# A change to a kernel

A Trainium2 kernel in Tile. Each change is traced through the code before it is run; then its result is given, and at the end why.

## The inputs

From the reference program:

~~~python
D_MODEL = 1024
BATCH = 1
SEQ = 512
DEPTH = 2
CHUNK = 64
N_META = 16
Q_BLOCK = 128
PAD = Q_BLOCK - N_META
N_A_LAYERS = DEPTH // 2
N_B_LAYERS = DEPTH - N_A_LAYERS
RMS_EPS = 1e-6
GN_EPS = 1e-5
ROPE_THETA = 10000.0
MASK_VALUE = -1e30
RET_HEADS = 4
RET_QK_DIM = D_MODEL // RET_HEADS
RET_V_DIM = 2 * D_MODEL // RET_HEADS
RET_IN = 2 * RET_HEADS * RET_QK_DIM + 2 * RET_HEADS * RET_V_DIM
MLA_HEADS = 8
MLA_NOPE = 128
MLA_ROPE = 64
MLA_V = 128
MLA_Q_RANK = 768
MLA_KV_RANK = 512
FFN_HIDDEN = ((8 * D_MODEL + 3 * 256 - 1) // (3 * 256)) * 256
kernel_name = "yoco_retention_mla_meta_chunk_causal_trunk"
_drawn_inputs = setup_inputs
def setup_inputs(seed: int = 0) -> dict:
    key = jax.random.key(seed)
    ks = jax.random.split(key, 24)
    f32 = jnp.float32
    res = (2 * DEPTH) ** -0.5
    def w(k, shape, fan_in, scale=1.0):
        return jax.random.normal(k, shape, f32) * (fan_in ** -0.5) * scale
    def gain(k, shape):
        return 1.0 + 0.02 * jax.random.normal(k, shape, f32)
    return {
        "x": jax.random.normal(ks[0], (BATCH, SEQ, D_MODEL), f32),
        "meta": jax.random.normal(ks[1], (N_META, D_MODEL), f32),
        "norm_mix_g": gain(ks[2], (DEPTH, D_MODEL)),
        "norm_ffn_g": gain(ks[3], (DEPTH, D_MODEL)),
        "ret_w_in": w(ks[4], (N_A_LAYERS, D_MODEL, RET_IN), D_MODEL),
        "ret_gn_g": gain(ks[5], (N_A_LAYERS, RET_HEADS * RET_V_DIM)),
        "ret_w_o": w(ks[6], (N_A_LAYERS, RET_HEADS * RET_V_DIM, D_MODEL), RET_HEADS * RET_V_DIM, res),
        "mla_norm_kv_g": gain(ks[7], (D_MODEL,)),
        "mla_w_kv_a": w(ks[8], (D_MODEL, MLA_KV_RANK + MLA_ROPE), D_MODEL),
        "mla_kv_a_norm_g": gain(ks[9], (MLA_KV_RANK,)),
        "mla_w_kv_b": w(ks[10], (MLA_KV_RANK, MLA_HEADS * (MLA_NOPE + MLA_V)), MLA_KV_RANK),
        "mla_w_q_a": w(ks[11], (N_B_LAYERS, D_MODEL, MLA_Q_RANK), D_MODEL),
        "mla_q_a_norm_g": gain(ks[12], (N_B_LAYERS, MLA_Q_RANK)),
        "mla_w_q_b": w(ks[13], (N_B_LAYERS, MLA_Q_RANK, MLA_HEADS * (MLA_NOPE + MLA_ROPE)), MLA_Q_RANK),
        "mla_w_o": w(ks[14], (N_B_LAYERS, MLA_HEADS * MLA_V, D_MODEL), MLA_HEADS * MLA_V, res),
        "ffn_w1": w(ks[15], (DEPTH, D_MODEL, FFN_HIDDEN), D_MODEL),
        "ffn_w3": w(ks[16], (DEPTH, D_MODEL, FFN_HIDDEN), D_MODEL),
        "ffn_w2": w(ks[17], (DEPTH, FFN_HIDDEN, D_MODEL), FFN_HIDDEN, res),
        "final_g": gain(ks[18], (D_MODEL,)),
    }
def setup_inputs(seed=0):
    import zlib
    import numpy as np
    out = dict(_drawn_inputs(seed))
    spreads = {}
    factors = {'norm_mix_g': 4.311,
     'norm_ffn_g': 5.255,
     'ret_gn_g': 8.0,
     'mla_norm_kv_g': 8.0,
     'mla_kv_a_norm_g': 8.0,
     'mla_q_a_norm_g': 8.0,
     'final_g': 2.907}
    for name, (base, spread) in spreads.items():
        noise = np.random.default_rng([zlib.crc32(name.encode()), seed]).standard_normal(out[name].shape)
        drawn = base * np.exp(spread * noise) if base else spread * noise
        out[name] = __import__('jax').numpy.asarray(drawn.astype(out[name].dtype))
    for name, factor in factors.items():
        out[name] = (out[name] * factor).astype(out[name].dtype)
    return out
~~~

## The kernel

This version passes the check below. Parts that the changes do not touch are left out, as marked.

~~~python
from contextlib import ExitStack
from functools import partial
import numpy as np
import concourse.bacc as bacc
import concourse.bass as bass
import concourse.tile as tile
from concourse import mybir
from concourse.bass_utils import run_bass_kernel_spmd
F32 = mybir.dt.float32
F32R = mybir.dt.float32r
BF16 = mybir.dt.bfloat16
AF = mybir.ActivationFunctionType
ALU = mybir.AluOpType
AX = mybir.AxisListType
PSUM = bass.MemoryType.PSUM
P = 128
D = 1024
KD = D // P
SEQ = 512
META = 16
T = SEQ + META
HT = T // 2
CHUNK = 64
RH = 4
RDV = 512
MH = 8
NOPE = 128
ROPE = 64
QRANK = 768
KVRANK = 512
HID = 2816
KH = HID // P
XOFF = 144
TW = XOFF + SEQ
RMS_EPS = 1e-6
GN_EPS = 1e-5
MASK = -1e30
WC = 1024
RING = 3
EW = 4 * HT
RET_SLOTS = 45
MLA_SLOTS = 53
PARTS = (3, 3, 3, 2)
Q1, Q2, Q3, Q7, Q6, Q5, Q4 = range(7)
GAINS = {"mix0": (0, 8), "ffn0": (8, 8), "kv": (16, 8), "mix1": (24, 8), "ffn1": (32, 8),
         "final": (40, 8), "kva": (48, 4), "qa": (52, 6), "gn": (58, 16)}
NG = 74
FILL = ((0, 0, 2, 1, 2), (2, 0, 2, 0, 1), (1, 0, 2, 2, 1), (1, 0, 1, 1, 2),
        (0, 1, 1, 1, 2), (1, 1, 1, 1, 2), (0, 1, 2, 2, 2), (0, 1, 0, 2, 2))
def drain(steps):
    for _ in steps:
        pass
class Filler:
    def __init__(self, work):
        self.work = work
    def step(self):
        while self.work:
            first = next(iter(self.work))
            try:
                return next(self.work[first])
            except StopIteration:
                del self.work[first]
    def steps(self, n):
        for _ in range(n):
            self.step()
    def until(self, name):
        while name in self.work:
            first = next(iter(self.work))
            drain(self.work.pop(first))
class Head:
    def __init__(self, k, n, kn, v, vi, qn, qr, krh, krl):
        self.k, self.nc = k, k.nc
        self.kn, self.v, self.vi, self.qn, self.qr, self.krh, self.krl = kn, v, vi, qn, qr, krh, krl
        self.p = [None] * 4
        self.pm = k.meta_p[n % 2]
    def scores(self, i):
        nc = self.nc
        scale = (NOPE + ROPE) ** -0.5
        kn, qn = self.kn, self.qn
        qs = slice(i * P, (i + 1) * P)
        nk = META + P * (i + 1)
        ps = self.k.ps()
        spans = [(0, max(nk, 256))] if nk <= 512 else [(0, HT), (HT, HT)]
# ... lines 84 to 98 left out
        mx = self.k.small.tile([P, 4], F32, tag="mx", name=self.k.name("mx"))
# ... lines 100 to 103 left out
        nc.vector.tensor_scalar(out=p[:, :nk], in0=p[:, :nk], scalar1=mx[:, 3:4], scalar2=None, op0=ALU.mult)
    def weights(self, i):
        k, nc, p = self.k, self.nc, self.p[i]
        qs = slice(i * P, (i + 1) * P)
        if i == 0:
            self.ph, self.pl = ([k.wide(F32R)[:, : 2 * SEQ].rearrange("p (j q) -> p j q", j=2) for _ in range(2)]
                                for _ in range(2))
            for z in (self.ph, self.pl):
                nc.vector.memset(z[1].bitcast(F32)[:, 1, 256:384], 0.0)
        pt = k.ps()
        for j in range(i + 1):
            nc.tensor.transpose(pt[:, j * P : (j + 1) * P], p[:, META + j * P : META + (j + 1) * P], k.ident)
        nc.tensor.transpose(pt[:META, 512 : 512 + P], p[:, :META], k.ident)
        ptv = pt[:, : (i + 1) * P].rearrange("p (j q) -> p j q", q=P)
        for j in range(0, i + 1, 2):
            js = slice(0, min(2, i + 1 - j))
            k.split(self.ph[j // 2][:, js, qs], self.pl[j // 2][:, js, qs], ptv[:, j : min(j + 2, i + 1)])
        k.stacked(self.pm[:, qs], pt[:META, 512 : 512 + P], 64)
    def values(self):
        k, nc = self.k, self.nc
        po = k.ps()
        c = slice(self.vi * P, (self.vi + 1) * P)
        for j in range(4):
            vh, vl = (u[:, c] for u in self.v[j])
            q0 = min(j, 2) * P
            ph, pl = (z[j // 2][:, j % 2, q0:] for z in (self.ph, self.pl))
            for t, (x, y) in enumerate(((vh, ph), (vh, pl), (vl, ph))):
                nc.tensor.matmul(po[:, q0:SEQ], x, y, start=j == 0 and t == 0, stop=False)
        nc.tensor.matmul(po[:, :SEQ], self.v[4][:, c], self.pm[:, :SEQ], start=False, stop=True)
        hi, lo = k.slot(F32R), k.slot(F32R)
        k.split(hi[:, :SEQ], lo[:, :SEQ], po[:, :SEQ])
        return hi, lo
class Quad:
    def __init__(self, k, src, size):
        self.k, self.src, self.n, self.f = k, src, size * P, {}
    def part(self, j):
        return self.src[:, j * self.n : (j + 1) * self.n]
    def mid(self, c1):
        pass
    def act(self):
        pass
    def fin(self, c2):
        pass
class Up(Quad):
    def __init__(self, k, src, size, m, x, hid, w):
        super().__init__(k, src, size)
        self.m, self.x, self.hid, self.w = m, x, hid, w
    def xs(self):
        return self.x
    def two(self, z):
        return z[:, : 2 * self.w].rearrange("p (h c) -> p h c", h=2)
    def mid(self, c1):
        self.t = self.k.temp()
        self.k.tt(self.two(self.t), c1, self.two(self.k.r), ALU.mult)
    def act(self):
        t = self.t[:, : 2 * self.w]
        self.k.nc.scalar.activation(out=t, in_=t, func=AF.Silu)
    def fin(self, c2):
        k, n = self.k, 2 * self.w
        u = self.k.temp()
        k.tt(self.two(u), c2, self.two(self.t), ALU.mult)
        if self.m % 2 == 0:
            k.vv = k.wide()[:, : 2 * n].rearrange("p (i c) -> p i c", i=2)
        k.tt(k.vv[:, self.m % 2], u[:, :n], k.acc[:, :n], ALU.mult)
        if self.m % 2:
            self.hid.append(k.vv)
class Down(Quad):
    def __init__(self, k, src, size, o, ops, first, done, full):
        super().__init__(k, src, size)
        self.o, self.ops, self.first, self.done, self.full = o, ops, first, done, full
    def xs(self):
        return [self.ops[j] for j in range(self.first, self.first + self.n // P)]
    def h(self, i):
        z = self.k.h[2 * self.o + i]
        return (z if self.full else z[:, META:]).rearrange("p (h c) -> p h c", h=2)
    def add(self, i, c, op):
        k, h = self.k, self.h(i)
        k.tt(h, *((c, h) if op == ALU.add else (h, c)), op)
        if self.done and not self.full:
            m = 2 * self.o + i
            k.square_add(k.acc[:, :SEQ], k.h[m][:, META:], m == 0)
    def mid(self, c1):
        self.add(0, c1, ALU.add)
    def fin(self, c2):
        self.add(1, c2, ALU.subtract)
class Kernel:
    def __init__(self, ctx, tc, a):
        self.tc, self.nc, self.a = tc, tc.nc, a
        nc = self.nc
        self.cp = ctx.enter_context(tc.tile_pool(name="const", bufs=1))
        self.small = ctx.enter_context(tc.tile_pool(name="small", bufs=6))
        self.tp = ctx.enter_context(tc.tile_pool(name="temps", bufs=4))
        self.open = {}
        self.n = 0
    def name(self, s):
        self.n += 1
        return f"{s}_{self.n}"
    def pool(self, name, side="left", bufs=1, space=None):
        kw = {"space": space} if space else {}
        self.n += 1
        c = self.tc.tile_pool(name=f"{name}{self.n}", bufs=bufs, side=side, reuse_waits="tile", **kw)
        self.open[name] = c
        return c.__enter__()
    def shut(self, *names):
        for n in names:
            self.open.pop(n).__exit__(None, None, None)
    def slot(self, dtype=F32, pool=None):
        return (pool or self.sp).tile([P, T], dtype, tag="slot", name=self.name("s"))
    def temp(self):
        return self.tp.tile([P, T], F32, tag="tmp", name=self.name("t"))
    def wide(self, dtype=F32):
        return self.tp.tile([P, EW], dtype, tag="wide", name=self.name("e"))
    def bank(self):
        return self.pp.tile([P, 512], F32, tag="bk", name=self.name("bk"))
    def ps(self):
        return self.pp.tile([P, 1024], F32, tag="ps", name=self.name("ps"))
    def const(self, shape, dtype=F32, name=None, src=None, eng=None):
        t = self.cp.tile(shape, dtype, tag=name, name=name)
        if src is not None:
            (eng or self.nc.gpsimd).dma_start(out=t, in_=src)
        return t
    @staticmethod
    def halves(ps):
        return ps.rearrange("p (h c) -> p h c", h=2)[:, :, :HT]
    @staticmethod
    def two(x):
        return x.rearrange("p (h c) -> p h c", h=2)
    def view(self, ps, full):
        return self.halves(ps) if full else ps[:, :SEQ]
    def cols(self, x, full):
        return self.two(x[:, :T]) if full else x[:, :SEQ]
    def tt(self, out, a, b, op):
        self.nc.vector.tensor_tensor(out=out, in0=a, in1=b, op=op)
    def split(self, hi, lo, src):
        self.nc.scalar.copy(out=hi, in_=src)
        self.tt(lo, src, hi.bitcast(F32), ALU.subtract)
    def stacked(self, dst, src, lo_at):
        hi_at = 96 - lo_at
        self.nc.scalar.copy(out=dst[:META], in_=src)
        self.tt(dst[lo_at : lo_at + META], src, dst[:META].bitcast(F32), ALU.subtract)
        self.nc.scalar.copy(out=dst[hi_at : hi_at + META], in_=src)
    def split_scaled(self, hi, lo, src, scale):
        self.nc.scalar.activation(out=hi, in_=src, func=AF.Copy, scale=scale)
        self.nc.vector.scalar_tensor_tensor(
            out=lo, in0=src, scalar=scale, in1=hi.bitcast(F32), op0=ALU.mult, op1=ALU.subtract)
    def raw(self):
        return self.wp.tile([P, WC], F32, tag="raw", name=self.name("raw"))
    def ring(self):
        return [self.wp.tile([P, WC], F32R, tag=t, name=self.name(t)) for t in ("whi", "wlo")]
    def weights(self, src, n=WC):
        raw, hi, lo = (z[:, :n] for z in (self.raw(), *self.ring()))
        self.nc.sync.dma_start(out=raw, in_=src)
        self.split(hi, lo, raw)
        return hi, lo
    def mm(self, ps, w, x, first, last, full):
        mm = self.nc.tensor.matmul
        for i, (p, q) in enumerate(((0, 0), (0, 1), (1, 0))):
            s, e = first and i == 0, last and i == 2
            if full:
                for h in range(2):
                    mm(ps[:, h * 512 : h * 512 + HT], w[p], x[q][:, h * HT : (h + 1) * HT], start=s, stop=e)
            else:
                mm(ps[:, :SEQ], w[p], x[q], start=s, stop=e)
    def gemm(self, src, m0, nm, x, full, chunk_k=8, evac=None, mid=None, mid_at=0):
        nk = len(x)
        for m in range(m0, m0 + nm):
            ps = self.ps()
            for k0 in range(0, nk, chunk_k):
                k1 = min(nk, k0 + chunk_k)
                hi, lo = self.weights(src[m][:, k0 * P : k1 * P], (k1 - k0) * P)
                for k in range(k0, k1):
                    c = slice((k - k0) * P, (k - k0 + 1) * P)
                    self.mm(ps, (hi[:, c], lo[:, c]), self.pair(x[k], full), k == 0, k == nk - 1, full)
            if mid and m == m0 + mid_at:
                mid()
            evac(m, ps)
            yield
    def pair(self, x, full):
        n = T if full else SEQ
        return x[0][:, :n], x[1][:, :n]
    def square_add(self, acc, x, first):
        if first:
            self.nc.scalar.activation(out=acc, in_=x, func=AF.Square)
        else:
            t = self.temp()
            tv = t[:, : acc.shape[-1]]
            self.nc.scalar.activation(out=tv, in_=x, func=AF.Square)
            self.tt(acc, acc, tv, ALU.add)
    def parted(self, acc, full):
        n = T if full else SEQ
        hi, lo = self.slot(F32R), self.slot(F32R)
        self.split(hi[:, :n], lo[:, :n], acc[:, :n])
        return hi, lo
    def colsum(self, acc, full):
        ps = self.ps()
        n, w = (T, HT) if full else (SEQ, SEQ)
        one, acc = (self.ones_r, acc) if isinstance(acc, tuple) else (self.ones, (acc,))
        for i, z in enumerate(acc):
            for h in range(n // w):
                self.nc.tensor.matmul(ps[:, h * 512 : h * 512 + w], one, z[:, h * w : (h + 1) * w],
                                      start=i == 0, stop=i == len(acc) - 1)
        return ps
    def rstd(self, r, acc, n, eps, full):
        self.root(r, self.colsum(acc, full), n, eps, full)
    def root(self, r, ps, n, eps, full):
        rv = self.cols(r, full)
        self.nc.scalar.activation(out=rv, in_=self.view(ps, full), func=AF.Sqrt, scale=1.0 / n, bias=eps)
        w = T if full else SEQ
        self.nc.vector.reciprocal(out=r[:, :w], in_=r[:, :w])
    def g(self, name, i):
        o = GAINS[name][0] + i
        return self.gains[:, o : o + 1]
    def run(self):
# ... lines 317 to 323 left out
        self.eps_rms = self.const([P, 1], name="eps_rms")
# ... lines 325 to 327 left out
        self.acc = self.const([P, T], name="acc")
        self.r = self.const([P, T], name="r")
        self.wp = self.pool("wp", bufs=RING)
        self.yp = self.pool("yp", "right", 8)
        self.metas("rm", KD)
        self.pp = self.pool("pp", bufs=4, space=PSUM)
        self.sp = self.pool("sp", bufs=RET_SLOTS)
        self.retention()
        self.shut("pp", "yp")
        self.ffn(0, True)
        self.metas("mm", 4)
        self.pp = self.pool("pp", bufs=4, space=PSUM)
        self.sp = self.pool("sp", bufs=MLA_SLOTS)
        self.mla()
        self.shut("pp", "sp", "mm")
        self.wx = self.pool("wx")
        self.xp = self.pool("xp", bufs=4)
        for k in range(KD):
            self.prep_ffn(1, k)
        self.ffn(1, False)
        self.shut("wp")
    def metas(self, name, n):
        pool = self.pool(name)
        make = lambda t, shape: pool.tile(shape, F32R, tag=t, name=self.name(t))
        self.meta_v = [make(f"meta_v{i}", [80, RDV]) for i in range(2)]
        self.meta_p = [make(f"meta_p{i}", [80, T]) for i in range(2)]
        self.xm = make("xm", [P, n, 48])
        for z in self.meta_v + self.meta_p + [self.xm]:
            self.nc.vector.memset(z.bitcast(F32), 0.0)
    def prep(self, k, name, acc, full):
        v = self.h[k] if full else self.h[k][:, META:]
        n = T if full else SEQ
        hi, lo = self.slot(F32R), self.slot(F32R)
        self.split_scaled(hi[:, :n], lo[:, :n], v, self.g(name, k))
        if acc is not None:
            self.square_add(acc[:, :n], v, k == 0)
        return hi, lo
    def prep_ffn(self, layer, k):
        full = layer == 0
        n = T if full else SEQ
        v = self.h[k] if full else self.h[k][:, META:]
        if k == 0:
            self.x = []
        if k % 2 == 0:
            self.vv = self.wide()[:, : 2 * n].rearrange("p (i c) -> p i c", i=2)
        self.nc.scalar.activation(out=self.vv[:, k % 2], in_=v, func=AF.Copy, scale=self.g(f"ffn{layer}", k))
        self.square_add(self.acc[:, :n], v, k == 0)
        if k % 2:
            self.x.extend(self.operands(self.xp, self.vv, n // 2))
    def prep_mla(self, k):
        if k == 0:
            self.x, self.xq = [], []
        self.x.append(self.prep(k, "kv", self.acc, True))
        self.xq.append(self.prep(k, "mix1", None, False))
    def retention(self):
        nc, a = self.nc, self.a
        src = (a["w_k"][0], a["w_k"][1], a["w_q"][0])
        w = []
        for i in range(3):
            z = [self.raw(), *self.ring()]
            w.append([[t[:, h * 512 : (h + 1) * 512] for t in z] for h in range(2)])
        (nc.gpsimd).dma_start(out=self.h[0], in_=a["xT"][:, 0])
        for z, y in zip(w, src):
# ... lines 391 to 401 left out
        x = []
        acc = self.slot()
        for k in range(KD):
            c = slice(k % 4 * P, (k % 4 + 1) * P)
            x.append(self.prep(k, "mix0", None, True))
            for ps, z in zip(pk + pq, w):
                raw, hi, lo = z[k // 4]
                self.split(hi[:, c], lo[:, c], raw[:, c])
                self.mm(ps, (hi[:, c], lo[:, c]), x[k], k == 0, k == KD - 1, True)
            self.square_add(acc, self.h[k], k == 0)
        ct, st = self.slot(), self.slot()
        nc.gpsimd.dma_start(out=ct, in_=a["trig"][:, 0])
        nc.gpsimd.dma_start(out=st, in_=a["trig"][:, 1])
        drain(self.gemm(a["w_q"], 1, 1, x, True, evac=lambda m, ps: pq.append(ps)))
        k, q = self.rotate(pk, ct, st), self.rotate(pq, ct, st)
        values = self.ret_values(0, x)
# ... lines 418 to 420 left out
        ps = self.colsum(acc, True)
# ... lines 422 to 427 left out
        for lo, hi, n in ((0, 4, P), (4, 5, META)):
# ... lines 429 to 432 left out
        project = None
# ... lines 434 to 459 left out
            def silu_gate(m, ps):
                t = self.temp()
                self.tt(self.two(t), self.halves(ps), self.two(r), ALU.mult)
                s = self.slot()
                nc.scalar.activation(out=s, in_=t, func=AF.Silu)
                gate.append(s)
# ... lines 466 to 472 left out
        self.wx = self.pool("wx")
        self.xp = self.pool("xp", bufs=4)
# ... lines 475 to 485 left out
    def meta_tiles(self, x):
        for k, z in enumerate(x):
            for i in range(2):
                self.nc.scalar.copy(out=self.xm[:, k, 32 * i : 32 * i + META], in_=z[i].bitcast(F32)[:, :META])
    def token_rows(self, x, xm, w, j, out):
        mm = self.nc.tensor.matmul
        ps = self.ps()
# ... lines 493 to 507 left out
        self.nc.scalar.copy(out=t, in_=ps[32:48, :256])
# ... lines 509 to 561 left out
        mm = self.nc.tensor.matmul
# ... lines 563 to 626 left out
    def operands(self, pool, vv, w):
        xp = pool.tile([P, 7, 2, HT], F32R, tag="xp", name=self.name("xp"))
        tm = self.wide()[:, : 4 * w].rearrange("p (j c) -> p j c", j=4)
        (b11, b12), (b21, b22) = ((vv[:, i, :w], vv[:, i, w : 2 * w]) for i in range(2))
        t7, t6, t5, t4 = (tm[:, q - Q7] for q in (Q7, Q6, Q5, Q4))
        for q, z in ((slice(Q1, Q3), vv[:, :, :w]), (Q3, b22)):
            self.split(xp[:, q, 0, :w], xp[:, q, 1, :w], z)
        self.tt(t5, b11, b12, ALU.subtract)
        self.tt(t6, b22, t5, ALU.add)
        self.tt(t7, b22, b12, ALU.subtract)
        self.tt(t4, t6, b21, ALU.subtract)
        yield xp
        self.split(xp[:, Q7:, 0, :w], xp[:, Q7:, 1, :w], tm)
    def quads(self, seq, w, start, hidden):
# ... lines 641 to 643 left out
        def load1(q):
            q.r1 = f3(q, self.raw())
            nc.sync.dma_start(out=q.r1, in_=q.src[:, : 2 * q.n].rearrange("p (j c) -> p j c", j=2))
        def load3(q):
            q.r3 = f3(q, self.wx.tile([P, WC], F32, tag="raw3", name=self.name("raw3"), bufs=2))
            nc.sync.dma_start(out=q.r3[:, 0], in_=q.part(1))
        def load2(q):
            q.r2 = f3(q, self.raw())
            nc.sync.dma_start(out=q.r2[:, 1], in_=q.part(2))
        def load4(q):
            q.r4 = self.wx.tile([P, WC // 2], F32, tag="raw4", name=self.name("raw4"))[:, : q.n]
            nc.sync.dma_start(out=q.r4, in_=q.part(3))
        def add1(q):
            nc.gpsimd.dma_start(out=q.r1[:, 1], in_=q.part(3), accum_op=ALU.add)
        def add3(q):
            nc.gpsimd.dma_start(out=q.r3[:, 0], in_=q.part(0), accum_op=ALU.add)
        def sum2(q):
            nc.vector.scalar_tensor_tensor(out=q.r2[:, 0], in0=q.r1[:, 0], scalar=-1.0, in1=q.r1[:, 1],
                                           op0=ALU.mult, op1=ALU.subtract)
        def sum4(q):
            self.tt(q.r3[:, 1], q.r2[:, 1], q.r2[:, 0], ALU.subtract)
        def group(q, raw, *names):
            hi, lo = (f3(q, z) for z in self.ring())
            self.split(hi, lo, raw)
            for j, p in enumerate(names):
                q.f[p] = hi[:, j], lo[:, j]
        def group4(q):
            hi, lo = (self.wx.tile([P, WC // 2], F32R, tag=t, name=self.name(t))[:, : q.n] for t in ("whi4", "wlo4"))
            self.split(hi, lo, q.r4)
            q.f[Q4] = hi, lo
        def product(q, bank, p, first):
            wt = q.f[p]
            for k, xp in enumerate(q.xs()):
                cs = slice(k * P, (k + 1) * P)
                for i, (u, v) in enumerate(((0, 0), (0, 1), (1, 0))):
                    nc.tensor.matmul(q.ps[:, bank, :w], wt[u][:, cs], xp[:, p, v, :w], start=first and k == 0 and i == 0,
                                     stop=False, skip_group_check=True)
        def copy(q, to, of):
            nc.scalar.copy(out=q.ps[:, to, :w], in_=q.ps[:, of, :w])
        def begin():
            a, b = seq[:2]
            load1(a)
            load3(a)
            load2(a)
            add1(a)
            add3(a)
            load4(a)
            load1(b)
            load3(b)
            add1(b)
            add3(b)
            sum2(a)
            group(a, a.r1, Q1, Q5)
            load2(b)
            sum4(a)
        def combine(q):
            self.tt(q.ps[:, 1::2, :w], q.ps[:, 1:3, :w], q.q5[:, None, :].to_broadcast([P, 2, w]), ALU.add)
        def period(i):
            q, nxt, far = (seq[j] if j < len(seq) else None for j in range(i, i + 3))
            prev = seq[i - 1] if i else None
            if q:
                q.ps = self.pp4[i % 2]
                product(q, 0, Q1, True)
                group(q, q.r2, Q6, Q2)
                if far:
                    load1(far)
                copy(q, 1, 0)
            if prev:
                group4(prev)
                if q:
                    load4(q)
                hidden(i)
                product(prev, 2, Q7, False)
                product(prev, 1, Q3, False)
                combine(prev)
                prev.mid(prev.ps[:, 0:2, :w])
            if nxt:
                sum2(nxt)
            if q:
                group(q, q.r3, Q7, Q3)
                if far:
                    add1(far)
                    load3(far)
                if nxt:
                    sum4(nxt)
                product(q, 3, Q5, True)
                if i == 0:
                    start()
                q.q5 = self.temp()[:, :w]
                nc.scalar.copy(out=q.q5, in_=q.ps[:, 3, :w])
            if nxt:
                group(nxt, nxt.r1, Q1, Q5)
                if far:
                    load2(far)
            if q:
                product(q, 1, Q6, False)
                copy(q, 2, 1)
            if prev:
                prev.act()
                product(prev, 2, Q4, False)
                prev.fin(prev.ps[:, 2:4, :w])
            if far:
                add3(far)
            if q:
                product(q, 0, Q2, False)
        begin()
        n0 = len(bb.instructions)
        for i in range(len(seq) + 1):
            period(i)
        behind = {}
        for j, ins in enumerate(bb.instructions):
            if j >= n0 and ins.engine in behind:
                self.tc.add_manual_dep(ins, behind[ins.engine], mybir.DependencyInfo(
                    mybir.DependencyClass.NoSync, mybir.DependencyReason.DATA), reason="order")
            behind[ins.engine] = ins.name
    def ffn(self, layer, full):
        nc, a = self.nc, self.a
        pool = self.pool("bk", bufs=1, space=PSUM)
        self.pp4 = [pool.tile([P, 4, 512], F32, tag=f"b{i}", name=f"b{i}_{layer}") for i in range(2)]
        w = HT if full else SEQ // 2
        n = 2 * w
        for z in self.pp4:
            for j in (1, 2):
                nc.tensor.matmul(z[:, j, :w], self.ones_r, self.x[0][:, 0, 0, :w], start=True, stop=False,
                                 skip_group_check=True)
        self.hp = self.pool("hp", "right", 3)
        x, r, acc = self.x, self.r, self.acc[:, :n]
        two = lambda z: z[:, :n].rearrange("p (h c) -> p h c", h=2)
        def root(bank):
            for h in range(2):
                c = slice(h * w, (h + 1) * w)
                nc.tensor.matmul(bank[:, :w], self.ones, acc[:, c], start=True, stop=True)
                nc.scalar.activation(out=r[:, c], in_=bank[:, :w], func=AF.Sqrt, scale=1.0 / D, bias=self.eps_rms[:, 0:1])
            nc.vector.reciprocal(out=r[:, :n], in_=r[:, :n])
        def start():
            root(self.pp4[1][:, 3])
            nc.scalar.activation(out=acc, in_=r[:, :n], func=AF.Copy, scale=-1.0)
        hid, ops, seq, room = [], [], [], []
        m = 0
        for part, size in enumerate(PARTS):
            end = min(2 * sum(PARTS[: part + 1]) + 2, KH) if part < 2 else KH
            while m < end:
                seq.append(Up(self, a[f"w13_{layer}"][m], KD // 2, m, x, hid, w))
                m += 1
            if part == 2:
                room += [(self.xp, len(seq) + 1)] * PARTS[3]
            for o in range(KD // 2):
                seq.append(Down(self, a[f"w2_{layer}_{part}"][o], size, o, ops, sum(PARTS[:part]), part == 3, full))
            if part < 2:
                room += [(self.hp, len(seq) + 1)] * 3
        room = [(self.hp, 0)] * 3 + room
        rest = []
        def hidden(i):
            if rest:
                drain(rest.pop())
            elif len(ops) < len(hid) and i >= room[len(ops)][1]:
                rest.append(self.operands(room[len(ops)][0], hid[len(ops)], w))
                ops.append(next(rest[0]))
        self.quads(seq, w, start, hidden)
        self.shut("hp", "xp", "wx")
        if not full:
            root(self.pp4[0][:, 0])
            for k in range(KD):
                hv = self.h[k][:, META:]
                nc.vector.scalar_tensor_tensor(out=hv, in0=hv, scalar=self.g("final", k), in1=r[:, :n],
                                               op0=ALU.mult, op1=ALU.mult)
                nc.sync.dma_start(out=a["outT"][:, k], in_=hv)
        self.shut("bk")
    def mla(self):
        nc, a = self.nc, self.a
        for k in range(KD):
            self.prep_mla(k)
        acc, xkv, xq = self.parted(self.acc, True), self.x, self.xq
        r = self.r
        ktr = self.slot()
        nc.gpsimd.dma_start(out=ktr, in_=a["ktrig"])
        qtr = [self.slot(), self.slot()]
        for i in range(2):
            nc.gpsimd.dma_start(out=qtr[i][:, :SEQ], in_=a["qtrig"][:, i])
# ... lines 823 to 830 left out
        kacc, qacc = self.slot(), self.slot()
        def evac_kv(m, ps):
            t = self.slot()
            self.tt(self.two(t), self.halves(ps), self.two(r), ALU.mult)
            craw.append(t)
            if m < 4:
                self.square_add(kacc, t, m == 0)
        def evac_q(m, ps):
            z = self.slot()
            self.tt(z[:, :SEQ], ps[:, :SEQ], r[:, META:], ALU.mult)
            qraw.append(z)
            self.square_add(qacc[:, :SEQ], z[:, :SEQ], m == 0)
        drain(self.gemm(a["w_kva"], 0, 5, xkv, True, evac=evac_kv,
                        mid=partial(self.rstd, r, acc, D, self.eps_rms[:, 0:1], True)))
        ckv, cq = [], []
        norm = self.normed(craw, kacc, "kva", KVRANK, True, ckv)
        steps = self.gemm(a["w_qa"], 0, QRANK // P, xq, False, evac=evac_q)
        next(steps)
        kr = craw.pop()
        next(norm)
        next(steps)
        t, u = self.temp(), self.temp()
        self.tt(t[0:ROPE], kr[0:ROPE], ktr[0:ROPE], ALU.mult)
        self.tt(u[0:ROPE], kr[ROPE:P], ktr[ROPE:P], ALU.mult)
        self.tt(t[0:ROPE], t[0:ROPE], u[0:ROPE], ALU.add)
        krh, krl = self.slot(F32R), self.slot(F32R)
# ... lines 857 to 859 left out
        for _ in steps:
# ... lines 861 to 863 left out
        kv = [None] * (MH // 2)
        qn = [None] * MH
        qrope, att = [None, None], []
        def keys_values(pr):
            kn = []
            whi, wlo = self.weights(a["w_kbk"][pr])
            for i in range(2):
                ps = self.ps()
                for k in range(4):
                    c = slice((i * 4 + k) * P, (i * 4 + k + 1) * P)
                    self.mm(ps, (whi[:, c], wlo[:, c]), ckv[k], k == 0, k == 3, True)
                hi, lo = self.slot(F32R), self.slot(F32R)
                self.split(self.two(hi), self.two(lo), self.halves(ps))
                kn.append((hi, lo))
                yield
            v = []
            kv[pr] = kn, v
            yield from self.mla_values(pr, ckv, v)
        def query(n):
            def evac(m, ps):
                hi, lo = self.slot(F32R), self.slot(F32R)
                self.split(hi[:, :SEQ], lo[:, :SEQ], ps[:, :SEQ])
                qn[n] = hi, lo
            yield from self.gemm(a["w_qbn"], n, 1, cq, False, evac=evac)
        def rotary(g):
            got = []
            steps = self.gemm(a["w_qbr"], 2 * g, 2, cq, False, evac=lambda m, ps: got.append(ps[:, :SEQ]))
            yield next(steps)
            next(steps)
            qrope[g] = [self.slot(F32R) for _ in range(4)]
            yield from self.rotate_queries(got, qtr, qrope[g])
        def project(pairs, g):
            while len(att) <= 2 * pairs[-1] + 1:
                yield
            w = [self.weights(a["w_mo"][pr, g]) for pr in pairs]
            for m in range(4 * g, 4 * g + 4):
                ps = self.ps()
                for i, pr in enumerate(pairs):
                    for k in range(2):
                        c = slice((m % 4 * 2 + k) * P, (m % 4 * 2 + k + 1) * P)
                        self.mm(ps, (w[i][0][:, c], w[i][1][:, c]), self.pair(att[2 * pr + k], False),
                                i == 0 and k == 0, i == len(pairs) - 1 and k == 1, False)
                hv = self.h[m][:, META:]
                self.tt(hv, ps[:, :SEQ], hv, ALU.add)
                yield
        first, second = keys_values(0), keys_values(1)
        next(first)
        norm = self.normed(qraw, qacc, "qa", QRANK, False, cq)
        next(norm)
        drain(first)
        for i, _ in enumerate(norm):
            if i % 2:
                next(second)
        drain(rotary(0))
        drain(second)
        drain(query(0))
        drain(query(1))
        order = {"q2": query(2), "kv2": keys_values(2), "q3": query(3), "r1": rotary(1), "q4": query(4),
                 "p0": project([0], 0), "p0b": project([0], 1), "q5": query(5), "kv3": keys_values(3), "q6": query(6),
                 "q7": query(7), "p1": project([1], 0), "p1b": project([1], 1), "p2": project([2], 0)}
        filler = Filler(order)
        prev = None
        for n in range(MH):
            pr, i = divmod(n, 2)
            filler.until(f"q{n}")
            kn, v = kv[pr]
            cur = Head(self, n, kn[i], v, i, qn[n], qrope[n // 4][n % 4], krh, krl)
            cur.scores(0)
# ... lines 932 to 942 left out
            cur.scores(3)
            cur.weights(1)
            filler.steps(FILL[n][4])
            cur.weights(2)
            prev = cur
        prev.weights(3)
        filler.step()
        att.append(prev.values())
        filler.until("p2")
        drain(project([3], 0))
        drain(project([2, 3], 1))
    def normed(self, raw, acc, name, n, full, out):
        w = T if full else SEQ
        r = self.slot()
        self.rstd(r, acc, n, self.eps_rms[:, 0:1], full)
        yield
        for k, z in enumerate(raw):
            self.nc.vector.scalar_tensor_tensor(out=z[:, :w], in0=z[:, :w], scalar=self.g(name, k), in1=r[:, :w],
                                                op0=ALU.mult, op1=ALU.mult)
            hi, lo = self.slot(F32R), self.slot(F32R)
            self.split(hi[:, :w], lo[:, :w], z[:, :w])
            out.append((hi, lo))
            yield
    def mla_values(self, pr, ckv, out):
        w = self.weights(self.a["w_kbv"][pr])
        w = [[u[:, k * 256 : (k + 1) * 256] for u in w] for k in range(4)]
        v = [(self.slot(F32R), self.slot(F32R)) for _ in range(2)]
        for j in range(5):
            if j < 4:
                c = (j % 2) * 256
                out.append([u[:, c : c + 256] for u in v[j // 2]])
            else:
                out.append(self.meta_v[pr // 2][:, pr % 2 * 256 : (pr % 2 + 1) * 256])
            self.token_rows(ckv, self.xm, w, j, out[j])
            yield
# ... lines 978 to 996 left out
def _blocks(w, cols=P):
    k, m = w.shape
    return np.ascontiguousarray(
        w.reshape(k // P, P, m // cols, cols).transpose(2, 1, 0, 3)).reshape(m // cols, P, k // P * cols)
def _pair(w1, w2):
    half = [z.reshape(-1, 2, P, P).transpose(1, 2, 0, 3).reshape(2, P, -1) for z in (w1, w2)]
    return np.ascontiguousarray(np.concatenate([half[0][0], half[1][0], half[0][1], half[1][1]], 1))
def _angles(dim):
    inv = np.float32(1.0) / (np.float32(10000.0) ** (np.arange(0, dim, 2, dtype=np.float32) / np.float32(dim)))
    ang = np.arange(T, dtype=np.float32)[None, :] * inv.astype(np.float32)[:, None]
    return np.cos(ang).astype(np.float32), np.sin(ang).astype(np.float32)
def _constants():
# ... lines 1009 to 1012 left out
    qtrig = np.stack([np.tile(c[:, META:], (4, 1)), np.tile(s[:, META:], (4, 1))], 1)
# ... lines 1014 to 1019 left out
    mm = np.arange(META)[:, None]
# ... lines 1021 to 1048 left out
    r1, r2 = wk[:, KVRANK : KVRANK + 32], wk[:, KVRANK + 32 :]
# ... lines 1050 to 1062 left out
def kernel(**inputs):
    arrays = _arrays(inputs)
    nc = bacc.Bacc("TRN2", target_bir_lowering=False, num_devices=1)
    a = {k: nc.dram_tensor(k, v.shape, mybir.dt.from_np(v.dtype), kind="ExternalInput").ap()
         for k, v in arrays.items()}
    a["outT"] = nc.dram_tensor("outT", (P, KD, SEQ), F32, kind="ExternalOutput").ap()
# ... lines 1069 to 1075 left out
~~~

## The check

Each version is built for the chip and then run in the instruction-level simulator with its race detector on. The run must end, and the outputs must be finite and agree with the reference within bounds. A version can fail by a data race, a semaphore race, a deadlock, NaN or inf, wrong values, a read of memory that it has not written, or a refusal by the build. The simulator fills memory that was never written with NaN and refuses most reads of bytes that still belong to an earlier tile. Tile gives a tile its slot at its first write; tiles of one tag take their slots in the order in which the code first writes them, while other ready work may be reordered; a deadlock over slots is found when the kernel is built. The race detector takes semaphore waits and drains, with what follows from them, as order. Queue order serves between TensorE's matmuls and transposes, except in the row-tile case below; on another engine it does not order a compute instruction's write after an earlier compute instruction's read, whatever the distance. It also counts as data races, when nothing orders them, two engines on one PSUM bank and 32-partition quadrant, reads included; two matmuls from different row tiles of one tiling mode into one bank and quadrant; and two Pool instructions in which different Q7 cores both read or both write the same 16 partitions, the cores being counted from each operand's start partition. A wait on an engine's compute instruction covers its earlier compute instructions. Most reads of SBUF or PSUM bytes last written under another tensor's name are refused, padding included.

## Change 1, to the kernel above

~~~diff
--- before.py
+++ after.py
@@ -39,8 +39,8 @@
 RING = 3
 EW = 4 * HT
 RET_SLOTS = 45
-MLA_SLOTS = 53
-PARTS = (3, 3, 3, 2)
+MLA_SLOTS = 45
+PARTS = (3, 3, 2, 3)
 Q1, Q2, Q3, Q7, Q6, Q5, Q4 = range(7)
 GAINS = {"mix0": (0, 8), "ffn0": (8, 8), "kv": (16, 8), "mix1": (24, 8), "ffn1": (32, 8),
          "final": (40, 8), "kva": (48, 4), "qa": (52, 6), "gn": (58, 16)}
@@ -69,7 +69,7 @@
             drain(self.work.pop(first))
 class Head:
     def __init__(self, k, n, kn, v, vi, qn, qr, krh, krl):
-        self.k, self.nc = k, k.nc
+        self.k, self.nc, self.n = k, k.nc, n
         self.kn, self.v, self.vi, self.qn, self.qr, self.krh, self.krl = kn, v, vi, qn, qr, krh, krl
         self.p = [None] * 4
         self.pm = k.meta_p[n % 2]
@@ -130,7 +130,8 @@
             for t, (x, y) in enumerate(((vh, ph), (vh, pl), (vl, ph))):
                 nc.tensor.matmul(po[:, q0:SEQ], x, y, start=j == 0 and t == 0, stop=False)
         nc.tensor.matmul(po[:, :SEQ], self.v[4][:, c], self.pm[:, :SEQ], start=False, stop=True)
-        hi, lo = k.slot(F32R), k.slot(F32R)
+        pool = k.yp if self.n >= 4 else None
+        hi, lo = k.slot(F32R, pool), k.slot(F32R, pool)
         k.split(hi[:, :SEQ], lo[:, :SEQ], po[:, :SEQ])
         return hi, lo
 class Quad:
@@ -138,7 +139,7 @@
         self.k, self.src, self.n, self.f = k, src, size * P, {}
     def part(self, j):
         return self.src[:, j * self.n : (j + 1) * self.n]
-    def mid(self, c1):
+    def mid(self, c11, c12):
         pass
     def act(self):
         pass
@@ -152,9 +153,11 @@
         return self.x
     def two(self, z):
         return z[:, : 2 * self.w].rearrange("p (h c) -> p h c", h=2)
-    def mid(self, c1):
+    def mid(self, c11, c12):
         self.t = self.k.temp()
-        self.k.tt(self.two(self.t), c1, self.two(self.k.r), ALU.mult)
+        for i, c in enumerate((c11, c12)):
+            cs = slice(i * self.w, (i + 1) * self.w)
+            self.k.tt(self.t[:, cs], c, self.k.r[:, cs], ALU.mult)
     def act(self):
         t = self.t[:, : 2 * self.w]
         self.k.nc.scalar.activation(out=t, in_=t, func=AF.Silu)
@@ -176,16 +179,19 @@
     def h(self, i):
         z = self.k.h[2 * self.o + i]
         return (z if self.full else z[:, META:]).rearrange("p (h c) -> p h c", h=2)
-    def add(self, i, c, op):
-        k, h = self.k, self.h(i)
-        k.tt(h, *((c, h) if op == ALU.add else (h, c)), op)
+    def squares(self, i):
         if self.done and not self.full:
             m = 2 * self.o + i
-            k.square_add(k.acc[:, :SEQ], k.h[m][:, META:], m == 0)
-    def mid(self, c1):
-        self.add(0, c1, ALU.add)
+            self.k.square_add(self.k.acc[:, :SEQ], self.k.h[m][:, META:], m == 0)
+    def mid(self, c11, c12):
+        h = self.h(0)
+        self.k.tt(h[:, 0], c11, h[:, 0], ALU.add)
+        self.k.tt(h[:, 1], c12, h[:, 1], ALU.add)
+        self.squares(0)
     def fin(self, c2):
-        self.add(1, c2, ALU.subtract)
+        h = self.h(1)
+        self.k.tt(h, h, c2, ALU.subtract)
+        self.squares(1)
 class Kernel:
     def __init__(self, ctx, tc, a):
         self.tc, self.nc, self.a = tc, tc.nc, a
@@ -264,13 +270,16 @@
                     mm(ps[:, h * 512 : h * 512 + HT], w[p], x[q][:, h * HT : (h + 1) * HT], start=s, stop=e)
             else:
                 mm(ps[:, :SEQ], w[p], x[q], start=s, stop=e)
-    def gemm(self, src, m0, nm, x, full, chunk_k=8, evac=None, mid=None, mid_at=0):
+    def gemm(self, src, m0, nm, x, full, chunk_k=8, evac=None, mid=None, mid_at=0, ready=()):
         nk = len(x)
         for m in range(m0, m0 + nm):
             ps = self.ps()
             for k0 in range(0, nk, chunk_k):
                 k1 = min(nk, k0 + chunk_k)
-                hi, lo = self.weights(src[m][:, k0 * P : k1 * P], (k1 - k0) * P)
+                if ready:
+                    hi, lo = ready.pop(0)
+                else:
+                    hi, lo = self.weights(src[m][:, k0 * P : k1 * P], (k1 - k0) * P)
                 for k in range(k0, k1):
                     c = slice((k - k0) * P, (k - k0 + 1) * P)
                     self.mm(ps, (hi[:, c], lo[:, c]), self.pair(x[k], full), k == 0, k == nk - 1, full)
@@ -335,15 +344,12 @@
         self.retention()
         self.shut("pp", "yp")
         self.ffn(0, True)
+        self.yp = self.pool("yp", "right", 8)
         self.metas("mm", 4)
         self.pp = self.pool("pp", bufs=4, space=PSUM)
         self.sp = self.pool("sp", bufs=MLA_SLOTS)
         self.mla()
-        self.shut("pp", "sp", "mm")
-        self.wx = self.pool("wx")
-        self.xp = self.pool("xp", bufs=4)
-        for k in range(KD):
-            self.prep_ffn(1, k)
+        self.shut("pp", "yp")
         self.ffn(1, False)
         self.shut("wp")
     def metas(self, name, n):
@@ -354,13 +360,11 @@
         self.xm = make("xm", [P, n, 48])
         for z in self.meta_v + self.meta_p + [self.xm]:
             self.nc.vector.memset(z.bitcast(F32), 0.0)
-    def prep(self, k, name, acc, full):
+    def prep(self, k, name, full, pool=None):
         v = self.h[k] if full else self.h[k][:, META:]
         n = T if full else SEQ
-        hi, lo = self.slot(F32R), self.slot(F32R)
+        hi, lo = self.slot(F32R, pool), self.slot(F32R, pool)
         self.split_scaled(hi[:, :n], lo[:, :n], v, self.g(name, k))
-        if acc is not None:
-            self.square_add(acc[:, :n], v, k == 0)
         return hi, lo
     def prep_ffn(self, layer, k):
         full = layer == 0
@@ -374,11 +378,6 @@
         self.square_add(self.acc[:, :n], v, k == 0)
         if k % 2:
             self.x.extend(self.operands(self.xp, self.vv, n // 2))
-    def prep_mla(self, k):
-        if k == 0:
-            self.x, self.xq = [], []
-        self.x.append(self.prep(k, "kv", self.acc, True))
-        self.xq.append(self.prep(k, "mix1", None, False))
     def retention(self):
         nc, a = self.nc, self.a
         src = (a["w_k"][0], a["w_k"][1], a["w_q"][0])
@@ -403,7 +402,7 @@
         acc = self.slot()
         for k in range(KD):
             c = slice(k % 4 * P, (k % 4 + 1) * P)
-            x.append(self.prep(k, "mix0", None, True))
+            x.append(self.prep(k, "mix0", True))
             for ps, z in zip(pk + pq, w):
                 raw, hi, lo = z[k // 4]
                 self.split(hi[:, c], lo[:, c], raw[:, c])
@@ -676,10 +675,8 @@
             for k, xp in enumerate(q.xs()):
                 cs = slice(k * P, (k + 1) * P)
                 for i, (u, v) in enumerate(((0, 0), (0, 1), (1, 0))):
-                    nc.tensor.matmul(q.ps[:, bank, :w], wt[u][:, cs], xp[:, p, v, :w], start=first and k == 0 and i == 0,
+                    nc.tensor.matmul(bank, wt[u][:, cs], xp[:, p, v, :w], start=first and k == 0 and i == 0,
                                      stop=False, skip_group_check=True)
-        def copy(q, to, of):
-            nc.scalar.copy(out=q.ps[:, to, :w], in_=q.ps[:, of, :w])
         def begin():
             a, b = seq[:2]
             load1(a)
@@ -697,26 +694,27 @@
             load2(b)
             sum4(a)
         def combine(q):
-            self.tt(q.ps[:, 1::2, :w], q.ps[:, 1:3, :w], q.q5[:, None, :].to_broadcast([P, 2, w]), ALU.add)
+            self.tt(q.ps[:, 0::2], q.ps[:, 0:2], q.q5[:, None, :].to_broadcast([P, 2, w]), ALU.add)
         def period(i):
             q, nxt, far = (seq[j] if j < len(seq) else None for j in range(i, i + 3))
             prev = seq[i - 1] if i else None
             if q:
-                q.ps = self.pp4[i % 2]
-                product(q, 0, Q1, True)
+                a, ps = self.banks[i % 2]
+                q.a, (q.b, q.d, q.c), q.ps = a[:, :w], (ps[:, j, :w] for j in range(3)), ps[:, :, :w]
+                product(q, q.a, Q1, True)
                 group(q, q.r2, Q6, Q2)
                 if far:
                     load1(far)
-                copy(q, 1, 0)
+                nc.scalar.copy(out=q.b, in_=q.a)
             if prev:
                 group4(prev)
                 if q:
                     load4(q)
                 hidden(i)
-                product(prev, 2, Q7, False)
-                product(prev, 1, Q3, False)
+                product(prev, prev.d, Q7, False)
+                product(prev, prev.b, Q3, False)
                 combine(prev)
-                prev.mid(prev.ps[:, 0:2, :w])
+                prev.mid(prev.a, prev.b)
             if nxt:
                 sum2(nxt)
             if q:
@@ -726,26 +724,25 @@
                     load3(far)
                 if nxt:
                     sum4(nxt)
-                product(q, 3, Q5, True)
+                product(q, q.c, Q5, True)
                 if i == 0:
                     start()
                 q.q5 = self.temp()[:, :w]
-                nc.scalar.copy(out=q.q5, in_=q.ps[:, 3, :w])
+                nc.scalar.copy(out=q.q5, in_=q.c)
             if nxt:
                 group(nxt, nxt.r1, Q1, Q5)
                 if far:
                     load2(far)
             if q:
-                product(q, 1, Q6, False)
-                copy(q, 2, 1)
+                product(q, q.a, Q2, False)
+                product(q, q.b, Q6, False)
+                nc.scalar.copy(out=q.d, in_=q.b)
             if prev:
                 prev.act()
-                product(prev, 2, Q4, False)
-                prev.fin(prev.ps[:, 2:4, :w])
+                product(prev, prev.d, Q4, False)
+                prev.fin(prev.ps[:, 1:3])
             if far:
                 add3(far)
-            if q:
-                product(q, 0, Q2, False)
         begin()
         n0 = len(bb.instructions)
         for i in range(len(seq) + 1):
@@ -759,11 +756,12 @@
     def ffn(self, layer, full):
         nc, a = self.nc, self.a
         pool = self.pool("bk", bufs=1, space=PSUM)
-        self.pp4 = [pool.tile([P, 4, 512], F32, tag=f"b{i}", name=f"b{i}_{layer}") for i in range(2)]
+        self.banks = [(pool.tile([P, 512], F32, tag=f"a{i}", name=f"a{i}_{layer}"),
+                       pool.tile([P, 3, 512], F32, tag=f"b{i}", name=f"b{i}_{layer}")) for i in range(2)]
         w = HT if full else SEQ // 2
         n = 2 * w
-        for z in self.pp4:
-            for j in (1, 2):
+        for _, z in self.banks:
+            for j in (0, 1):
                 nc.tensor.matmul(z[:, j, :w], self.ones_r, self.x[0][:, 0, 0, :w], start=True, stop=False,
                                  skip_group_check=True)
         self.hp = self.pool("hp", "right", 3)
@@ -776,7 +774,7 @@
                 nc.scalar.activation(out=r[:, c], in_=bank[:, :w], func=AF.Sqrt, scale=1.0 / D, bias=self.eps_rms[:, 0:1])
             nc.vector.reciprocal(out=r[:, :n], in_=r[:, :n])
         def start():
-            root(self.pp4[1][:, 3])
+            root(self.banks[1][0])
             nc.scalar.activation(out=acc, in_=r[:, :n], func=AF.Copy, scale=-1.0)
         hid, ops, seq, room = [], [], [], []
         m = 0
@@ -786,7 +784,7 @@
                 seq.append(Up(self, a[f"w13_{layer}"][m], KD // 2, m, x, hid, w))
                 m += 1
             if part == 2:
-                room += [(self.xp, len(seq) + 1)] * PARTS[3]
+                room += [(self.xp, len(seq) + 1)] * 2
             for o in range(KD // 2):
                 seq.append(Down(self, a[f"w2_{layer}_{part}"][o], size, o, ops, sum(PARTS[:part]), part == 3, full))
             if part < 2:
@@ -802,7 +800,7 @@
         self.quads(seq, w, start, hidden)
         self.shut("hp", "xp", "wx")
         if not full:
-            root(self.pp4[0][:, 0])
+            root(self.banks[0][0])
             for k in range(KD):
                 hv = self.h[k][:, META:]
                 nc.vector.scalar_tensor_tensor(out=hv, in0=hv, scalar=self.g("final", k), in1=r[:, :n],
@@ -811,9 +809,12 @@
         self.shut("bk")
     def mla(self):
         nc, a = self.nc, self.a
+        first = [self.weights(a["w_kva"][0])]
+        xkv = [self.prep(k, "kv", True) for k in range(KD)]
+        xq = []
         for k in range(KD):
-            self.prep_mla(k)
-        acc, xkv, xq = self.parted(self.acc, True), self.x, self.xq
+            self.square_add(self.acc, self.h[k], k == 0)
+        acc = self.parted(self.acc, True)
         r = self.r
         ktr = self.slot()
         nc.gpsimd.dma_start(out=ktr, in_=a["ktrig"])
@@ -840,8 +841,10 @@
             self.tt(z[:, :SEQ], ps[:, :SEQ], r[:, META:], ALU.mult)
             qraw.append(z)
             self.square_add(qacc[:, :SEQ], z[:, :SEQ], m == 0)
-        drain(self.gemm(a["w_kva"], 0, 5, xkv, True, evac=evac_kv,
-                        mid=partial(self.rstd, r, acc, D, self.eps_rms[:, 0:1], True)))
+        for m, _ in enumerate(self.gemm(a["w_kva"], 0, 5, xkv, True, evac=evac_kv, ready=first,
+                                        mid=partial(self.rstd, r, acc, D, self.eps_rms[:, 0:1], True))):
+            for k in range(2 * m, min(2 * m + 2, KD)):
+                xq.append(self.prep(k, "mix1", False, self.yp if k < 4 else None))
         ckv, cq = [], []
         norm = self.normed(craw, kacc, "kva", KVRANK, True, ckv)
         steps = self.gemm(a["w_qa"], 0, QRANK // P, xq, False, evac=evac_q)
@@ -905,6 +908,8 @@
                                 i == 0 and k == 0, i == len(pairs) - 1 and k == 1, False)
                 hv = self.h[m][:, META:]
                 self.tt(hv, ps[:, :SEQ], hv, ALU.add)
+                if 3 in pairs:
+                    self.prep_ffn(1, m)
                 yield
         first, second = keys_values(0), keys_values(1)
         next(first)
@@ -949,6 +954,9 @@
         filler.step()
         att.append(prev.values())
         filler.until("p2")
+        self.shut("sp", "mm")
+        self.wx = self.pool("wx")
+        self.xp = self.pool("xp", bufs=4)
         drain(project([3], 0))
         drain(project([2, 3], 1))
     def normed(self, raw, acc, name, n, full, out):
~~~

### Trace

1. The hunks, in order.
- `MLA_SLOTS` goes from 53 to 45. `PARTS` becomes (3, 3, 2, 3).
- `Head` keeps `n`, and heads 4 to 7 put their output halves in `k.yp`.
- `mid` takes two operands. `Up` and `Down` work on `c11` and `c12`, and the squares get their own method.
- `gemm` takes `ready`, a list of weights already loaded.
- `run` opens `yp` (right, 8 slots) before MLA, and closes `pp` and `yp` after it. `prep` loses `acc` and gains `pool`, and `prep_mla` goes.
- In `quads`, `product` gets the bank itself, Q2 runs before Q6, and `copy` is inlined. `pp4` becomes `banks`: one-bank tiles a0, a1 and three-bank tiles b0, b1.
- `room` uses the literal 2.
- `mla` loads the first weights early, makes `xq` during the w_kva product with k < 4 in `yp`, calls `prep_ffn(1, m)` in `project`, and closes `sp` and `mm` before the last projections.

2. FFN banks. PSUM use is 1+1+3+3 = 8 banks, as before. The old order was a, b, d, c = 0, 1, 2, 3; the new tile holds b, d, c = 0, 1, 2. `combine` writes `0::2` (b, c) from `0:2` (b, d), which matches the old `1::2` from `1:3`. `fin` reads `1:3` (d, c), the old `2:4`. The seeding matmuls set the written bits on j = 0, 1, that is b and d, the two banks ScalarE seeds. Banks a and c start with `first=True`. Mapping confirmed.

3. Does Q2 spoil the copy that seeds b? `nc.scalar.copy(out=q.b, in_=q.a)` stands before the Q2 product in code, so b receives Q1 alone, and a later becomes Q1+Q2. `mid(prev)` reads a one period later. `root(self.banks[1][0])` writes a1 in period 0, and Q1 of period 1 overwrites with `start=True`. No fault here.

4. `PARTS`. The sequence is 8 Up, 4 Down, 6 Up, 4 Down, 8 Up, 4 Down, 4 Down, or 38 entries. `room` is hp×3 at 0, hp×3 at 13, hp×3 at 23, xp×2 at 31, for 11 = 3+3+2+3 operands. Operands 6 and 7 feed entries 30 to 33; 8, 9 and 10 feed 34 to 37. Operands 9 and 10 begin in periods 31 and 33, and the rest of 10 is drained by `hidden(34)`, before Q5 of period 34. Its Q1 was written in period 33. The w2 layout is in `_arrays`, partly left out, so the host side cannot be judged.

5. Closing `sp` early. `filler.until("p2")` drains everything before and including p2. The two remaining projections read heads 4 to 7, whose 4×2 = 8 tiles are in `yp`. The `xq` tiles there were last read by w_qa. `h[m]` has its final value when `prep_ffn(1, m)` runs: rows 0 to 3 after p0, p1, p2 and [3]; rows 4 to 7 after p0b, p1b and [2, 3]. Pools on each side close in stack order.

6. Does `sp` at 45 hold what is live early? At the end of w_kva: xkv 16, parted acc 2, ktr 1, qtr 2, kacc 1, qacc 1, craw 5 and xq 4 to 7 = 8, or 36 at most. During the norm xkv leaves, so `ckv` and `qraw` fit. This stage fits in 45.

7. Is a later stage larger? The code order is: keys_values(0) drained; the qa norm with three steps of keys_values(1); rotary(0); the rest of keys_values(1); query(0); query(1). The tiles that must still be alive at query(0) are:
- `ckv`: KVRANK/128 = 4 pairs, 8 slots, read by keys_values(2) and (3);
- `cq`: QRANK/128 = 6 pairs, 12 slots, read by queries up to 7;
- `krh, krl`: 2, handed to every head;
- `qtr`: 2, read again by rotary(1);
- pair 0: `kn` 2×2 = 4 and `v` 2×2 = 4, so 8;
- pair 1: 8 likewise, first read by head 2;
- `qrope[0]`: 4.
The total is 8+12+2+2+8+8+4 = 44. `qn[0]` asks for two more, making 46, and `qn[1]` makes 48. The old 53 covered this; 45 does not.

8. Can an early release save it? `qn[0].hi` takes slot 45 and `qn[0].lo` needs one of the others freed. Tiles of a tag get slots in code order, so no later `slot` tile may come first, though work needing no slot can move forward. Each holder is tested:
- `ckv` is freed only after keys_values(3), whose earlier products evacuate into new `slot` tiles and hold `ps` tiles (four, in order) until then.
- `cq` is freed only after query 7, with the same obstacle.
- `qtr` is freed after rotary(1), which allocates `slot` tiles and stands after q2, kv2 and q3.
- Pair 0, `qrope[0]` and `krh`/`krl` are freed by heads, and head 0 takes `qn[0]`, the pair whose low half is waiting. Some of `scores` is left out, but its `kn, qn = self.kn, self.qn` is printed.
- Pair 1 is freed by heads 2 and 3, later still.
None can finish first. The `self.ps()` tile of query(0) is also held until `lo` is written by `self.split(hi[:, :SEQ], lo[:, :SEQ], ps[:, :SEQ])`.

9. Correction to be tested: could the idle `yp` help? `query` calls `self.slot(F32R)` without a pool, so it draws on `sp`. The eight `yp` slots freed by `xq` stay unused until head 4's output. The eight slots moved relieve the xq stage and the heads from 4 on, but not the point before head 0. Left-out lines in `rotate_queries` could only add slots to this count.

10. Weighing. Bank renaming, Q2 order, operand rooms and the early pool close all trace clean on printed lines. The slot demand of 46 to 48 against 45 at query(0) and query(1) is independent of schedule and is met while the kernel is built. The forecast is a deadlock over `sp` slots: the write of `qn[0].lo` waits for a release that depends on that write.

Verdict before the run: it deadlocks (chance of passing: 7 in 100).

### Result

The version deadlocked.

~~~text
DeadlockException: Deadlock detected!
Tile whi_1526_11259 (needed by I-11262, InstTensorCopy from kernel.py::244) is waiting for a slot of tag 'whi' of pool 'wp1' (bufs=3); all of that tag's slots are held by whi_1478_10972, whi_1483_11000, whi_1504_11120.
Tile s_1463_10910 (needed by I-10912, InstTensorTensor from kernel.py::242) is waiting for a slot of tag 'slot' of pool 'sp1255' (bufs=45); all of that tag's slots are held by s_1285_9862, s_1286_9863, s_1346_10285, s_1347_10286, s_1354_10328, s_1355_10329, s_1362_10369, s_1363_10370, s_1370_10410, s_1371_10411, s_1378_10451, s_1379_10452, s_1384_10494, s_1385_10495, s_1389_10528, s_1390_10529, s_1394_10538, s_1395_10539, s_1396_10540, s_1397_10541, s_1404_10618, s_1405_10619, s_1406_10623, s_1407_10624, s_1412_10658, s_1413_10659, s_1414_10663, s_1415_10664, s_1416_10668, s_1417_10669, s_1419 [cut]
Tile ps_1476_10970 (needed by I-10977, InstMatmult from kernel.py::272) is waiting for a slot of tag 'ps' of pool 'pp1254' (bufs=4); all of that tag's slots are held by ps_1458_10884, ps_1464_10913, ps_1470_10942, ps_1473_10956.
Tile raw_1585_11548 (needed by I-11551, InstDMACopy from kernel.py::261) is waiting for a slot of tag 'raw' of pool 'wp1' (bufs=3); all of that tag's slots are held by raw_1525_11258, raw_1546_11361, raw_1554_11412.
If the tiles on a line above must be live at the same time, raise bufs= for their tag or give some of them another tag.
  line 1077, in kernel: with tile.TileContext(nc) as tc:
~~~

## Trying a fix

Steps 7 and 8 found this: `s_1463_10910` is `qn[0].lo`, blocked at 45 `slot` tiles, and `ps_1458_10884` is query(0)'s bank. The holder list is cut. A repair must keep eight tiles in the idle `yp`; pair 1's keys and values outlive `xq` and end before head 4's output.

~~~diff
--- before.py
+++ after.py
@@ -876,5 +876,6 @@
                     c = slice((i * 4 + k) * P, (i * 4 + k + 1) * P)
                     self.mm(ps, (whi[:, c], wlo[:, c]), ckv[k], k == 0, k == 3, True)
-                hi, lo = self.slot(F32R), self.slot(F32R)
+                pool = self.yp if pr == 1 else None
+                hi, lo = self.slot(F32R, pool), self.slot(F32R, pool)
                 self.split(self.two(hi), self.two(lo), self.halves(ps))
                 kn.append((hi, lo))
@@ -975,5 +976,6 @@
         w = self.weights(self.a["w_kbv"][pr])
         w = [[u[:, k * 256 : (k + 1) * 256] for u in w] for k in range(4)]
-        v = [(self.slot(F32R), self.slot(F32R)) for _ in range(2)]
+        pool = self.yp if pr == 1 else None
+        v = [(self.slot(F32R, pool), self.slot(F32R, pool)) for _ in range(2)]
         for j in range(5):
             if j < 4:
~~~

The 44 live tiles before query(0) become 36 in `sp`, so both queries reach 40. With `yp` full, the early heads have 45 + 8 = 53 places, as in the passing kernel, and no space is added. From head 2 on, freed pair 1 slots no longer serve `sp`; the count there peaks near 45, likely, since filler placement is left out. A second fault in the FFN part could still appear, but its printed lines trace clean. Chance of passing: 77 in 100.

The patched version passed the check.

The patched version passed; it was not run on a chip. It cures the slot shortage with `MLA_SLOTS = 45` and `yp` at 8 kept, and gives up no part of the change. The two edits were tested only together. "query(0)'s bank" is wrong: `ps` tiles are `[P, 1024]` fp32, two banks. That a repair must keep eight tiles in `yp` is not shown: at query(1) the demand of 48 exceeds 45 by three, and moving fewer tiles was not tried. The later peak near 45 guessed at left-out filler lines. The pass shows that the build finds an order, not the peak.

## Why change 1 failed

The rule is Tile's: a tile takes its slot at its first write, and tiles of one tag are first written in code order, so a write that has no slot waits for an earlier holder to be released. If each such release needs work that itself depends on that write, or on a later tile of the tag, the build finds no order. The passing kernel was protected by `MLA_SLOTS = 53` in `sp`.

On a chip. The build stops while the instructions are being ordered, so no program exists and nothing reaches a chip.

The trace in hindsight. The forecast was right. Steps 7 and 8 decided it and hold: the count of 44, the two tiles that `qn[0]` adds, and the lack of an early release. The result settles step 9 as well: idle `yp` slots do not help a tile asked for without a pool. The patched version gives them to pair 1 and passes, with the FFN hunks of steps 2 to 4 and the early pool close of step 5 left in place. Step 4 left the w2 layout in `_arrays` open; the patched version agrees with the reference within the check's bounds.

To carry over. When a pool's `bufs` is cut because some tiles moved to another pool, recount the live tiles at every stage, not only at the stages the move relieves. Here the build stopped between the two stages that were relieved.
